# A change to a kernel

A Trainium2 kernel in raw Bass. Each change is traced through the code before it is run; then its result is given, and at the end why.

## The inputs

From the reference program:

~~~python
D_MODEL = 1024
BATCH = 1
SEQ = 256
DEPTH = 1
HEAD_DIM = 64
A_HEADS = 8
B_HEADS = 8
N_SELF_HEADS = A_HEADS + B_HEADS
W_A = A_HEADS * HEAD_DIM
W_B = B_HEADS * HEAD_DIM
MOBA_BLOCK = 256
MOBA_TOPK = 3
MOBA_Q_CHUNK = 64
Q_BLOCK = 128
DSA_KV_RANK = 256
IDX_HEADS = 8
IDX_DIM = 32
DSA_TOPK = 256
REL_BUCKETS = 32
REL_MAX_DIST = 128
X_HEADS = 4
W_X = X_HEADS * HEAD_DIM
MEM_LEN = 256
N_GROUPS = 4
EXPERTS_PER_GROUP = 8
N_EXPERTS = N_GROUPS * EXPERTS_PER_GROUP
EXPERT_TOPK = 2
D_EXPERT = 512
MOE_BLOCK = 256
EPS = 1e-6
NEG = -1e30
OFF_AQ = 0
OFF_AK = OFF_AQ + W_A
OFF_AV = OFF_AK + W_A
OFF_BQ = OFF_AV + W_A
OFF_CKV = OFF_BQ + W_B
OFF_IQ = OFF_CKV + DSA_KV_RANK
OFF_IK = OFF_IQ + IDX_HEADS * IDX_DIM
OFF_IW = OFF_IK + IDX_DIM
OFF_GA = OFF_IW + IDX_HEADS
OFF_GB = OFF_GA + D_MODEL
IN_COLS = OFF_GB + D_MODEL
kernel_name = 'hybrid_moba_dsa_hmoe_block'
_drawn_inputs = setup_inputs
def setup_inputs(seed: int = 0) -> dict:
    key = jax.random.key(seed)
    ks = jax.random.split(key, 26)
    def nrm(k, shape, scale):
        return jax.random.normal(k, shape, jnp.float32) * scale
    def gain(k, shape):
        return 1.0 + 0.02 * jax.random.normal(k, shape, jnp.float32)
    L = DEPTH
    return {
        'x': nrm(ks[0], (BATCH, SEQ, D_MODEL), 1.0),
        'mem': nrm(ks[1], (BATCH, MEM_LEN, D_MODEL), 1.0),
        'rel_bias': nrm(ks[2], (REL_BUCKETS, N_SELF_HEADS), 0.5),
        'final_norm': gain(ks[3], (D_MODEL,)),
        'norm_mix': gain(ks[4], (L, D_MODEL)),
        'w_in': nrm(ks[5], (L, D_MODEL, IN_COLS), D_MODEL ** -0.5),
        'ckv_norm': gain(ks[6], (L, DSA_KV_RANK)),
        'w_uk': nrm(ks[7], (L, DSA_KV_RANK, W_B), DSA_KV_RANK ** -0.5),
        'w_uv': nrm(ks[8], (L, DSA_KV_RANK, W_B), DSA_KV_RANK ** -0.5),
        'w_oa': nrm(ks[9], (L, W_A, D_MODEL), W_A ** -0.5),
        'w_ob': nrm(ks[10], (L, W_B, D_MODEL), W_B ** -0.5),
        'w_out': nrm(ks[11], (L, D_MODEL, D_MODEL), D_MODEL ** -0.5),
        'norm_x': gain(ks[12], (L, D_MODEL)),
        'mem_norm': gain(ks[13], (L, D_MODEL)),
        'wq_x': nrm(ks[14], (L, D_MODEL, W_X), D_MODEL ** -0.5),
        'wk_x': nrm(ks[15], (L, D_MODEL, W_X), D_MODEL ** -0.5),
        'wv_x': nrm(ks[16], (L, D_MODEL, W_X), D_MODEL ** -0.5),
        'wo_x': nrm(ks[17], (L, W_X, D_MODEL), W_X ** -0.5),
        'norm_moe': gain(ks[18], (L, D_MODEL)),
        'w_group': nrm(ks[19], (L, D_MODEL, N_GROUPS), D_MODEL ** -0.5),
        'b_group': nrm(ks[20], (L, N_GROUPS), 0.01),
        'w_router': nrm(ks[21], (L, D_MODEL, N_EXPERTS), D_MODEL ** -0.5),
        'b_router': nrm(ks[22], (L, N_EXPERTS), 0.01),
        'w1': nrm(ks[23], (L, N_EXPERTS, D_MODEL, D_EXPERT), D_MODEL ** -0.5),
        'w3': nrm(ks[24], (L, N_EXPERTS, D_MODEL, D_EXPERT), D_MODEL ** -0.5),
        'w2': nrm(ks[25], (L, N_EXPERTS, D_EXPERT, D_MODEL), D_EXPERT ** -0.5),
    }
def setup_inputs(seed=0):
    import zlib
    import numpy as np
    out = dict(_drawn_inputs(seed))
    spreads = {}
    factors = {'final_norm': 9.034,
     'ckv_norm': 4.828,
     'norm_x': 4.887,
     'mem_norm': 4.769,
     'b_group': 33.496,
     'b_router': 43.473,
     'norm_moe': 8.0}
    for name, (base, spread) in spreads.items():
        noise = np.random.default_rng([zlib.crc32(name.encode()), seed]).standard_normal(out[name].shape)
        drawn = base * np.exp(spread * noise) if base else spread * noise
        out[name] = jnp.asarray(drawn.astype(out[name].dtype))
    for name, factor in factors.items():
        out[name] = (out[name] * factor).astype(out[name].dtype)
    return out
~~~

## The kernel

This version passes the check below. Parts that the changes do not touch are left out, as marked.

~~~python
import math
from contextlib import ExitStack
import numpy as np
import concourse.bass as bass
from concourse import mybir
ALU = mybir.AluOpType
ACT = mybir.ActivationFunctionType
AX_X = mybir.AxisListType.X
F32 = mybir.dt.float32
F32R = mybir.dt.float32r
I32 = mybir.dt.int32
BF16 = mybir.dt.bfloat16
P = 128
T, D = 256, 1024
TT = T // P
# ... lines 16 to 25 left out
EXPERTS = GROUPS * PER_GROUP
# ... lines 27 to 40 left out
SHARE = P // SLOTS
STEPS = EXPERTS // SHARE
# ... lines 43 to 55 left out
TURNS = STEPS // UNROLL
TURN_CHUNKS = UNROLL * MOE_CHUNKS
ALL_UNITS = STEPS * MOE_CHUNKS
# ... lines 59 to 130 left out
def decoder_layer(nc, x, mem, rel_bias, final_norm, norm_mix, w_in, ckv_norm, w_uk, w_uv, w_oa, w_ob,
                  w_out, norm_x, mem_norm, wq_x, wk_x, wv_x, wo_x, norm_moe, w_group, b_group,
                  w_router, b_router, w1, w3, w2, consts, buckets, below, out):
    with ExitStack() as ctx:
# ... lines 135 to 150 left out
        xn = sb("xn", [P, TT, D])
# ... lines 152 to 177 left out
        logit = xn[:].rearrange("p a b -> p (a b)")[:, 0:12 * P].rearrange("p (i h c) -> p i h c", i=2, h=2)
# ... lines 179 to 191 left out
        rstd = sb("rstd", [P, 6, 2])
# ... lines 193 to 205 left out
        most_i = sb("most_i", [P, 1], I32)
        mem_sb = ga[:].rearrange("p a b -> p (a b)").rearrange("p (t d) -> p t d", t=TT)
        junk = gb
        relu = xn
# ... lines 210 to 223 left out
        xprobT = flat(xn[:]).rearrange("p (h m t) -> p h m t", h=X_HEADS, m=2)
# ... lines 225 to 236 left out
        ps = ctx.enter_context(nc.psum_tensor("ps", [P, 8, 512], F32))
# ... lines 238 to 254 left out
        xn_set = [sem(f"xn_set{t}") for t in range(TT)]
# ... lines 256 to 282 left out
        routed, most_set = sem("routed"), sem("most_set")
# ... lines 284 to 287 left out
        y_left_done, y_copied_a, y_copied_v, added = (
            sem("y_left_done"), sem("y_copied_a"), sem("y_copied_v"), sem("added"))
        summed, again_done, fsq, frstd_set, out_written = (
            sem("summed"), sem("again_done"), sem("fsq"), sem("frstd_set"), sem("out_written"))
        left_weighted, left_set = sem("left_weighted"), sem("left_set")
        var_left_set, last_half_in = sem("var_left_set"), sem("last_half_in")
        out_set = [sem(f"out_set{t}") for t in range(TT)]
# ... lines 295 to 345 left out
        def weights_landed(eng, name):
            if name == "ikw":
                eng.wait_ge(ikw_in, 16)
            elif name == "iq":
# ... lines 350 to 363 left out
        def _(sp):
# ... lines 365 to 372 left out
            def fill(name, parts):
# ... lines 374 to 377 left out
                elif c >= RING:
# ... lines 379 to 439 left out
            def load(q):
# ... lines 441 to 447 left out
                elif step == 0 and j < 8:
                    load_slice(j % 2, 0, j // 2, SLICE, ring[s], slot_in[s])
                elif step == STEPS - 1 and j in (8, 9):
# ... lines 451 to 453 left out
                elif step == STEPS - 1 and j == 10:
                    load_slice(2, step * SHARE, 2, SLICE, ring[s], slot_in[s])
                elif step == STEPS - 1 and j == 11:
# ... lines 457 to 476 left out
            for i in range(1, MOE_RING):
# ... lines 478 to 484 left out
                    chunk_done(LAST_JOB[[c for c, slot in zip(CHUNKS, CHUNK_SLOT) if slot == s][-1]])
                elif s == 3:
                    job_computed(sp, "qx1")
                elif s == 8:
                    job_computed(sp, "out3")
                elif s in (4, 5, 9):
                    job_computed(sp, "vm")
                elif s == 10:
                    sp.wait_ge(logits_done, TT)
                q = i if i < EXTRA_UNIT else i + 1
                if q in EARLY_HALF:
                    load_half(q, 1 - EARLY_HALF[q], slot_in[s])
                else:
                    load(q)
                if s == 1:
                    load_half(11, EARLY_HALF[11], early_half_in[11])
                elif s == 3:
                    weights_split(sp, "vm")
                    for early in (10, 8, 9):
                        load_half(early, EARLY_HALF[early], early_half_in[early])
            s = MOE_SLOTS[ring_place(FIRST_AGAIN) - MOE_RING]
            first_expert = FIRST_AGAIN // MOE_CHUNKS * SHARE + FIRST_AGAIN % MOE_CHUNKS
            for half in range(2):
                sp.wait_ge((half_used, chunk_used)[half], 1)
                at = slice(half * SLOT // 2, (half + 1) * SLOT // 2)
                sp.dma_start(ring[s][:, at].unsqueeze(1), expert_weights[0][:, first_expert:first_expert + 1, at]
                             ).then_inc((again_half_in, slot_in[s])[half], 16)
            for q in range(FIRST_AGAIN + 1, ALL_UNITS):
                i = ring_place(q) - MOE_RING
                sp.wait_ge(chunk_used, (i if i < EXTRA_UNIT else i + 1) + 1)
                load(q)
            sp.dma_start(fgain, final_norm.rearrange("(a d) -> a d", a=1).to_broadcast([P, D])).then_inc(fgain_in, 16)
            def load_again(turn, expert):
                for j in range(TURN_CHUNKS):
                    sp.wait_ge(chunk_used, sp.snap(turn * TURN_CHUNKS + (ALL_UNITS + j - AGAIN_RING + 1)))
                    sp.sem_inc(chunk_asked, 1)
                    e = sp.snap(expert + (j // MOE_CHUNKS * SHARE + j % SHARE))
                    s, _ = again_landed(j)
                    load_unit(j % MOE_CHUNKS // SHARE, e, s, slot_in[s])
            sp.wait_ge(most_set, 1)
            fullest = sp.value_load(most_i[0:1, 0:1], min_val=0, max_val=T)
            with sp.If(fullest > SLOTS):
                with sp.Fori(1, ROUNDS) as r:
                    with sp.If(fullest > r * SLOTS):
                        with sp.Fori(0, TURNS) as g:
                            load_again((r - 1) * TURNS + g, g * (UNROLL * SHARE))
# ... lines 531 to 540 stand in the diff
        def _(pe):
            def gains_turned():
                pe.wait_ge(gain0_in, 16)
                pe.transpose(ps[:, 1, 0:KD], gain_rows, ident[0:KD, 0:KD]).then_inc(gain0_turned, 1)
                keep_warm(1)
            def turn(src, ready, between=None):
                for t in range(TT):
                    if t and between:
                        between()
                    pe.wait_ge(ready[t], 1)
                    for b in range(4):
                        for k in range(2 * b, 2 * b + 2):
                            m = pe.transpose(turned[:, k, t * P:(t + 1) * P], src[:, t, k * P:(k + 1) * P], ident)
                        if t == TT - 1:
                            m.then_inc(turn_done, 1)
            def turn_residual(b):
                pe.wait_ge(resid_set, b + 1)
                for k in range(2 * b, 2 * b + 2):
                    for t in range(TT):
                        m = pe.transpose(turned[:, k, t * P:(t + 1) * P], x_sb[:, t, k * P:(k + 1) * P], ident)
                m.then_inc(turn_done, 1)
            h = (h_high, h_low)
            def h_ready(n):
                def ready(k):
                    if k % 2 == 0:
                        pe.wait_ge(h_low_set, 4 * n + k // 2 + 1)
                return ready
            def begin(name):
                b, n = job(name)
                if n > 1:
                    pe.wait_ge(proj_free[b], n - 1)
                return ps[:, b, :]
            def end(ins, name):
                ins.then_inc(proj_done[job(name)[0]], 1)
            def columns(name, w, src, blocks, width):
                o = begin(name)
                kk = w.shape[1]
                for i, c in enumerate(blocks):
                    for k in range(kk):
                        m = pe.matmul(o[:, i * width:(i + 1) * width], w[:, k, c * P:(c + 1) * P], src[:, k, :],
                                      start=(k == 0), stop=(k == kk - 1))
                end(m, name)
                return m
            def rows(name, w, src, tiles, c0, n):
                o = begin(name)
# ... lines 586 to 639 left out
            turn(xn, xn_set, gains_turned)
# ... lines 641 to 915 left out
            def expert_step(it, unit, slices_in=False, slices_out=False):
# ... lines 917 to 924 left out
                pe.wait_ge(sel_made, it + 1)
                pe.wait_ge(actT_copied, it + 1)
                pe.wait_ge(selwT_copied, it + 1)
                def gather():
                    for k in range(KD):
                        for t in range(TT):
                            m = pe.matmul(ps[:, 6 + k // 4, (k % 4) * P:(k % 4 + 1) * P],
                                          xn[:, t, k * P:(k + 1) * P], sel[:, t], start=(t == 0), stop=(t == TT - 1))
                        if k % 4 == 3:
                            m.then_inc(xe_done, 1)
                def gather_first(i):
                    if i:
                        pe.wait_ge(first_copied, max(i, 2))
                    for j in range(2):
                        bank, at = first_place(i, j)
                        for t in range(TT):
                            m = pe.matmul(ps[:, bank, at:at + P], xn[:, t, (2 * i + j) * P:(2 * i + j + 1) * P],
# ... lines 942 to 949 left out
                pe.wait_ge(y_copied_a, it + 1)
                pe.wait_ge(y_copied_v, it + 1)
# ... lines 952 to 967 left out
                else:
                    for matrix in range(2):
                        w = [unit(SHARE * matrix + e).rearrange("p (k n) -> p k n", k=KD) for e in range(SHARE)]
                        for k in range(KD):
                            if matrix == 0 and k % 4 == 0:
                                pe.wait_ge(xe_copied, it * 2 + k // 4 + 1)
                            for e in range(SHARE):
                                m = up_matmul(matrix, k, e, w[e][:, k, :])
                                if k == KD - 1:
                                    m.then_inc(chunk_used, 1)
                if slices_in:
                    start_sum(1, 0)
                    start_sum(1, 1)
                    counts()
                pe.wait_ge(xe_copied, it * 2 + 2)
                pe.wait_ge(sel_set, it + 1)
                for t in range(TT):
                    m = pe.transpose(ps[:, 7, t * P:(t + 1) * P], selw[:, t], ident)
                m.then_inc(selwT_done, 1)
                pe.wait_ge(act_set, it + 2)
                if slices_in:
                    pe.wait_ge(count_read, 1)
                for f in range(FC):
                    m = pe.transpose(ps[:, 6, f * P:(f + 1) * P], act_sb[:, f * P:(f + 1) * P], ident)
                m.then_inc(actT_done, 1)
                pe.wait_ge(actT_copied, it + 2)
                if slices_out:
                    w = [unit(8 + i).rearrange("p (e f n) -> p e f n", e=2, f=2) for i in range(2)]
                    for f in range(2):
                        for c in range(2):
                            for e in range(SHARE):
                                m = down_matmul(c, f, e, w[e // 2][:, e % 2, f, 512 * c:512 * c + 512])
                    m.then_inc(chunk_used, 2)
                    w = unit(10).rearrange("p (e n) -> p e n", e=SHARE)
                    for c in range(2):
                        for e in range(SHARE):
                            m = down_matmul(c, 2, e, w[:, e, 512 * c:512 * c + 512])
                    m.then_inc(chunk_used, 1)
                    w = unit(11).rearrange("p (e n) -> p e n", e=SHARE)
                    for c in range(2):
                        if c:
                            pe.wait_ge(last_half_in, 16)
                        for e in range(SHARE):
                            m = down_matmul(c, 3, e, w[:, e, 512 * c:512 * c + 512])
                        m.then_inc((y_left_done, chunk_used)[c], 1)
                else:
                    w = [unit(8 + e).rearrange("p (f n) -> p f n", f=FC) for e in range(SHARE)]
                    for c in range(2):
                        for f in range(FC):
                            for e in range(SHARE):
                                m = down_matmul(c, f, e, w[e][:, f, 512 * c:512 * c + 512])
                                if c == 1 and f == FC - 1:
                                    m.then_inc(chunk_used, 1)
# ... lines 1021 to 1029 stand in the diff
                            m.then_inc(summed, 1)
                m.then_inc(added, 1)
# ... lines 1032 to 1038 stand in the diff
                        return slot_extra
                    s, value = unit_landed(it * MOE_CHUNKS + j)
                    pe.wait_ge(slot_in[s], value)
                    if it == 0 and j in EARLY_HALF:
                        pe.wait_ge(early_half_in[j], 16)
                    elif it * MOE_CHUNKS + j == FIRST_AGAIN:
# ... lines 1045 to 1054 stand in the diff
                            for u in range(UNROLL):
                                def unit_again(j):
                                    s, value = again_landed(u * MOE_CHUNKS + j)
                                    per_turn = 16 * (TURN_CHUNKS // AGAIN_RING)
                                    pe.wait_ge(slot_in[s], (g + (r - 1) * TURNS) * per_turn + value)
# ... lines 1060 to 1065 stand in the diff
                return act.activation(junk, src, ACT.Square, accum_out=ssq[:, n, t:t + 1]).then_inc(signal, 1)
            def scaled(src, n, t):
                return act.activation(xn[:, t, :].rearrange("p (k q) -> p k q", k=KD),
                                      src.rearrange("p (q k) -> p k q", k=KD), ACT.Copy, scale=rstd[:, n, t:t + 1])
            def split_turned(n, b, g, high):
                act.wait_ge(turn_done, 4 * n + b + 1)
                for k in range(2 * b, 2 * b + 2):
                    m = act.activation(high[:, k, :], turned[:, k, :], ACT.Copy, scale=gain[:, g, k:k + 1])
                m.then_inc(h_high_set, 1)
            def split_weights(u):
                name = SPLITS[u]
                weights_landed(act, name)
                if u >= 2:
                    job_computed(act, SPLITS[u - 2])
                for src, dst in pieces(name, w_high):
                    m = act.activation(dst, src, ACT.Copy)
                m.then_inc(split_high, 1)
            def after(name):
                u = SPLITS.index(name) + 2
                if u < len(SPLITS):
                    split_weights(u)
            def copy_job(name, dst, src=None):
                o = job_computed(act, name)
                evacuates(act.activation(dst, o if src is None else src(o), ACT.Copy), name)
            for t in range(TT):
                act.wait_ge(x_in[t], 16)
                square(x_sb[:, t, :], 0, t, xn[:, t, :], squares[t])
            act.wait_ge(rstd_set[1], 1)
            act.activation(xn[:, 1, :], x_sb[:, 1, :], ACT.Copy, scale=rstd[:, 0, 1:2]).then_inc(xn_set[1], 1)
            split_weights(0)
            act.wait_ge(gain0_set, 1)
            for b in range(2, 4):
                split_turned(0, b, 0, h_high)
            split_weights(1)
            act.wait_ge(mem_in, 16)
            square(mem_sb[:, 0, :], 1, 0, junk[:, 0:4, :].rearrange("p a b -> p (a b)"), squares[0])
            copy_job("iq", iqT[:].rearrange("p a b -> p (a b)"))
            after("iq")
            o = job_computed(act, "ikw")
            act.activation(ikT[2 * IDX_DIM:3 * IDX_DIM, :], o[2 * IDX_DIM:3 * IDX_DIM, 0:T], ACT.Copy)
            act.activation(ikT[3 * IDX_DIM:, :], o[2 * IDX_DIM:3 * IDX_DIM, 0:T], ACT.Copy).then_inc(keys_set, 1)
            act.wait_ge(keys_set, 2)
            act.wait_ge(iw_scaled, 1)
            act.sem_inc(proj_free[job("ikw")[0]], 1)
            after("ikw")
# ... lines 1111 to 1113 left out
            act.activation(mem_sb[:, 0, :], mem_sb[:, 0, :], ACT.Copy, scale=rstd[:, 1, 0:1]).then_inc(mem_scaled[0], 1)
# ... lines 1115 to 1123 left out
            for t in range(TT):
                m = act.activation(ckvn[:, t, :].rearrange("p (k q) -> p k q", k=2),
                                   o[:, t * RANK:(t + 1) * RANK].rearrange("p (q k) -> p k q", k=2),
                                   ACT.Copy, scale=rstd[:, 4, t:t + 1])
# ... lines 1128 to 1132 left out
            for name, buf in (("aq", aqT), ("ak", akT)):
# ... lines 1134 to 1136 left out
                if name == "aq":
# ... lines 1138 to 1140 left out
                    for r in range(2):
                        m = act.activation(ckvT[:, r, :], o[:, r * T:(r + 1) * T], ACT.Copy, scale=gain_c[:, r:r + 1])
# ... lines 1143 to 1152 left out
            def copy_probT(n):
# ... lines 1154 to 1156 left out
                act.activation(probT[:, n % 2, 0, :], ps[:, 6, 0:3 * P], ACT.Copy).then_inc(probT_copied_a, 1)
            def copy_o(n):
                act.wait_ge(o_done, n + 1)
                dst = (oA if n < 4 else oB)[0][:, n % 4, :]
                act.activation(dst.rearrange("p (t c) -> p t c", t=TT), ps[:, 6:8, 3 * P:4 * P],
                               ACT.Copy).then_inc(o_copied, 1)
            def gate_job(branch, i):
                o = job_computed(act, f"{branch}{i}")
                buf = ga if branch == "ga" else gb
                m = act.activation(pair(buf, i), o, ACT.Tanh, scale=0.5)
                evacuates(m, f"{branch}{i}")
            def evacuate_job(name):
                if name[0] == "g":
                    gate_job(name[:2], int(name[2]))
                elif name[0] == "b":
# ... lines 1172 to 1195 left out
            for i in range(4):
                after(f"ob{i}")
                act.wait_ge(merge_added, i + 1)
                act.activation(pair(h_high, i), pair(ga, i), ACT.Copy).then_inc(merge_high, 1)
# ... lines 1200 to 1208 left out
            square(x_sb[:, 0, :], 2, 0, xn[:, 0, :], squares[0])
            split_turned(2, 3, 2, tT_high)
            after("out3")
            for c in range(2):
                copy_job(f"qx{c}", qxT[:, c, :], lambda o: o[:, 0:T])
            def cross_exp(h):
                act.wait_ge(xmax_set, h + 1)
                for t in range(TT):
                    m = act.activation(xprob[:, h, t, :], ps[:, 2 + h, t * MEM:(t + 1) * MEM], ACT.Exp,
                                       scale=qscale[:, t:t + 1], bias=xnmax[:, h, t:t + 1],
                                       accum_out=xsum[:, h, t:t + 1])
                m.then_inc(xexp_set, 1)
            def cross_copy(h):
                act.wait_ge(xpT_done, h + 1)
                act.activation(xprobT[:, h].rearrange("p a b -> p (a b)"), ps[:, 6, :], ACT.Copy).then_inc(xpT_copied_a, 1)
            cross_exp(0)
            cross_exp(1)
            cross_exp(2)
            cross_exp(3)
            cross_copy(0)
            copy_job("vm", vm.rearrange("p a b -> p (a b)"))
            cross_copy(2)
            for c in range(2):
                copy_job(f"ox{c}", oxT[:].rearrange("p a b -> p (a b)")[:, c * T:(c + 1) * T], lambda o: o[:, 0:T])
            for i in range(4):
                act.wait_ge(xturned, i + 1)
                act.activation(xT[:, 4 * (i % 2):4 * (i % 2) + 4, (i // 2) * P:(i // 2 + 1) * P],
                               ps[:, 2 + i, :].rearrange("p (k t) -> p k t", k=4), ACT.Copy).then_inc(xT_copied, 1)
                if i == 1:
                    square(x_sb[:, 0, :], 3, 0, xn[:, 0, :], squares[0])
            act.wait_ge(rstd_set[0], 4)
            scaled(x_sb[:, 0, :], 3, 0).then_inc(xn_set[0], 1)
            act.wait_ge(rstd_set[1], 4)
            scaled(x_sb[:, 1, :], 3, 1).then_inc(xn_set[1], 1)
            act.wait_ge(rexp_asked, 1)
            act.activation(rt[:, 7], rt[:, 10], ACT.Exp)
            act.activation(rt[:, 13, :, 0:GROUPS], rt[:, 12, :, 0:GROUPS], ACT.Exp).then_inc(rexp_set, 1)
            def expert_step(it):
                act.wait_ge(selwT_done, it + 2)
                act.wait_ge(added, it + 1)
                act.activation(selwT, ps[:, 7, 0:T], ACT.Copy).then_inc(selwT_copied, 1)
                act.wait_ge(chunk_used, it * MOE_CHUNKS + 8)
                act.wait_ge(act_set, it + 1)
                act.activation(silu_sb, ps[:, 4, :].rearrange("p (q f) -> p f q", f=FC), ACT.Silu).then_inc(silu_set, 1)
                act.wait_ge(y_left_done, it + 1)
# ... lines 1254 to 1284 stand in the diff
            def mark(ins):
                steps[0] += 1
                ins.then_inc(dve_step, 1)
            def then(ins):
                mark(ins)
                dve.wait_ge(dve_step, steps[0])
            def wait_marked():
                dve.wait_ge(dve_step, steps[0])
            def square(src, n, junk):
                dve.tensor_tensor_reduce(junk, src, src, 1.0, 0.0, ALU.mult, ALU.add,
                                         ssq[:, n, 1:2]).then_inc(squares[1], 1)
            def split_turned(i, b, g, high, low):
                if i == 0 and b < 2:
                    dve.wait_ge(h_first_set, b + 1)
                else:
                    dve.wait_ge(h_high_set, 4 * i + b - 1)
                for k in range(2 * b, 2 * b + 2):
                    m = dve.scalar_tensor_tensor(low[:, k, :], turned[:, k, :], gain[:, g, k:k + 1],
                                                 high[:, k, :].bitcast(F32), ALU.mult, ALU.subtract)
                m.then_inc(h_low_set, 1)
            def after(name):
                u = SPLITS.index(name) + 2
                if u < len(SPLITS) and SPLITS[u] not in POOL_LOW:
                    low_weights(dve, SPLITS[u])
            dve.memset(score[:, 0:P], 0.0).then_inc(zeros_set, 1)
            dve.memset(half[:], -0.5).then_inc(half_set, 1)
            dve.memset(wanted[:], -TAKEN)
            dve.wait_ge(rstd_set[0], 1)
            dve.tensor_scalar(xn[:, 0, :], x_sb[:, 0, :], rstd[:, 0, 0:1], None, ALU.mult).then_inc(xn_set[0], 1)
            dve.wait_ge(gain0_turned, 1)
            dve.tensor_copy(gain[:, 0, :], ps[:, 1, 0:KD]).then_inc(gain0_set, 1)
            dve.wait_ge(gain0_set, 1)
            for b in range(2):
                dve.wait_ge(turn_done, b + 1)
                for k in range(2 * b, 2 * b + 2):
                    m = dve.tensor_scalar(h_high[:, k, :], turned[:, k, :], gain[:, 0, k:k + 1], None, ALU.mult)
                m.then_inc(h_first_set, 1)
            low_weights(dve, SPLITS[0])
            for b in range(4):
                split_turned(0, b, 0, h_high, h_low)
            low_weights(dve, SPLITS[1])
            dve.wait_ge(tab_in, 48)
            dve.wait_ge(biasrow_done, 1)
            dve.tensor_tensor(bias_rows, ps[0:2 * HEADS, 7, 0:3 * P], below_sb, ALU.add).then_inc(biasrow_set, 1)
            dve.wait_ge(mem_in, 16)
# ... lines 1330 to 1332 left out
            dve.tensor_scalar(iwT, o[3 * IDX_DIM:IKW, 0:T], IDX_HEADS ** -0.5 * IDX_DIM ** -0.5, None,
                              ALU.mult).then_inc(iw_scaled, 1)
# ... lines 1335 to 1337 left out
            dve.tensor_scalar(mem_sb[:, 1, :], mem_sb[:, 1, :], rstd[:, 1, 1:2], None, ALU.mult).then_inc(mem_scaled[1], 1)
# ... lines 1339 to 1342 left out
            for b in range(2):
                dve.wait_ge(relu_set, b + 1)
                for h in range(4):
                    if b + h:
                        wait_marked()
                    for t in range(TT):
                        seg = slice(0, P) if t == 0 else slice(P, 3 * P)
                        first = const[:, K_CAUSAL:K_CAUSAL + 3 * P][:, seg]
                        m = dve.scalar_tensor_tensor(score[:, seg], relu4[:, h, seg], iw[:, t, 4 * b + h:4 * b + h + 1],
                                                     first if b + h == 0 else score[:, seg], ALU.mult, ALU.add)
# ... lines 1353 to 1374 left out
            then(dve.tensor_scalar(unpicked[:], score[:], TAKEN / 2, NEG, ALU.is_gt, ALU.mult))
            def logits(n):
# ... lines 1377 to 1383 left out
                dve.scalar_tensor_tensor(buf[:, :, P:3 * P], ps[:, b0:b0 + 2, P:3 * P], SCALE,
                                         bias[:, 2 * n:2 * n + 2, :], ALU.mult, ALU.add)
                dve.scalar_tensor_tensor(buf[:, :, 0:P], ps[:, b0:b0 + 2, 0:P], SCALE,
                                         bias[:, 2 * n:2 * n + 2, P:T], ALU.mult, ALU.add).then_inc(s_read, 1)
# ... lines 1388 to 1392 left out
            def normalise(n):
                dve.wait_ge(exp_set, n + 1)
                then(dve.reciprocal(erec[:, n, :], esum[:, n, :]))
                for h in range(2):
                    for t in range(TT):
                        m = dve.tensor_scalar(logit[:, n % 2, h, segs[t]], logit[:, n % 2, h, segs[t]],
                                              erec[:, n, 2 * h + t:2 * h + t + 1], None, ALU.mult)
# ... lines 1400 to 1413 left out
            def evacuate_a(name):
                if name and name[:2] == "oa":
                    o = job_computed(dve, name)
                    part_a = pair(ga, int(name[2]))
                    evacuates(dve.tensor_tensor(part_a, o, part_a, ALU.mult), name)
# ... lines 1419 to 1439 left out
            for i in range(4):
                o = job_computed(dve, f"ob{i}")
                evacuates(dve.tensor_tensor(pair(gb, i), o, pair(gb, i), ALU.mult), f"ob{i}")
# ... lines 1443 to 1456 left out
            dve.tensor_tensor(w_rt[:], w_rt[:], gain[:, 4, :].unsqueeze(2).to_broadcast([P, KD, N_RT]),
                              ALU.mult).then_inc(router_set, 1)
# ... lines 1459 to 1465 left out
            square(x_sb[:, 1, :], 2, xn[:, 1, :])
# ... lines 1467 to 1470 left out
            dve.tensor_scalar(qscale[:], rstd[:, 2, :], SCALE, None, ALU.mult).then_inc(qscale_set, 1)
            dve.wait_ge(qscale_set, 1)
            def cross_max(h):
# ... lines 1474 to 1476 left out
                dve.tensor_tensor(xnmax[:, h, :], xnmax[:, h, :], qscale[:], ALU.mult).then_inc(xmax_set, 1)
            def cross_normalise(h):
                dve.wait_ge(xexp_set, h + 1)
                then(dve.reciprocal(xrec[:, h, :], xsum[:, h, :]))
                for t in range(TT):
                    m = dve.tensor_scalar(xprob[:, h, t, :], xprob[:, h, t, :], xrec[:, h, t:t + 1], None, ALU.mult)
# ... lines 1483 to 1498 left out
            square(x_sb[:, 1, :], 3, xn[:, 1, :])
            dve.memset(rt[:, 0, :, 0:8], 2 * NEG)
            for t in range(TT):
                dve.wait_ge(rstd_set[t], 4)
                dve.wait_ge(logits_done, t + 1)
                m = dve.scalar_tensor_tensor(rl[:, t, :], ps[:, 6 + t, P:P + N_RT], rstd[:, 3, t:t + 1], b_rt[:],
                                             ALU.mult, ALU.add)
# ... lines 1506 to 1533 left out
            def read_counts():
# ... lines 1535 to 1537 left out
                dve.tensor_copy(most_i[:], most[:]).then_inc(most_set, 1)
            def finish_routing():
# ... lines 1540 to 1542 left out
                then(dve.tensor_tensor(rt[:, 6], rt[:, 7], chosen[:], ALU.mult))
                then(dve.tensor_reduce(rs[:, 1, :], rt[:, 6], AX_X, ALU.add))
                then(dve.tensor_tensor(rs[:, 2, :], rs[:, 0, :], rs[:, 1, :], ALU.mult))
                then(dve.reciprocal(rs[:, 3, :], rs[:, 2, :]))
                then(dve.tensor_tensor(weight, rt[:, 6], rs[:, 3, :].unsqueeze(2).to_broadcast([P, TT, EXPERTS]),
                                       ALU.mult))
            slots = const[:, K_SLOT:K_SLOT + SLOTS].unsqueeze(1).unsqueeze(1).to_broadcast([P, TT, SHARE, SLOTS])
            def expert_step(it, experts, r, first=False):
                if first:
                    dve.wait_ge(rank_done, 1)
                else:
                    dve.wait_ge(moved, r + 1)
                dve.wait_ge(selwT_done, it + 1)
                dve.tensor_tensor(sel, (rank if first else place)[:, :, experts].unsqueeze(3)
                                  .to_broadcast([P, TT, SHARE, SLOTS]), slots, ALU.is_equal).then_inc(sel_made, 1)
                if first:
                    dve.tensor_copy(place, rank).then_inc(moved, 1)
                    for j in range(2):
                        dve.wait_ge(first_done, j + 1)
                        bank, at = first_place(0, j)
                        dve.tensor_tensor(xeT[:, j, :], ps[:, bank, at:at + P],
                                          gain[:, 3, j:j + 1].to_broadcast([P, P]), ALU.mult).then_inc(first_copied, 1)
                    for i in range(1, 4):
                        dve.wait_ge(first_done, i + 2)
                        at = i // 2 * 2 * P
                        dve.tensor_tensor(xeT[:, 2 * i:2 * i + 2, :],
                                          ps[:, 6 + i % 2, at:at + 2 * P].rearrange("p (k s) -> p k s", k=2),
                                          gain[:, 3, 2 * i:2 * i + 2].unsqueeze(2).to_broadcast([P, 2, P]),
                                          ALU.mult).then_inc(first_copied, 1)
                        if i == 1:
                            finish_routing()
                dve.wait_ge(sel_made, it + 1)
                dve.tensor_tensor(selw, sel, weight[:, :, experts].unsqueeze(3).to_broadcast([P, TT, SHARE, SLOTS]),
                                  ALU.mult).then_inc(sel_set, 1)
                if first:
                    read_counts()
                for b in range(0 if first else 2):
                    dve.wait_ge(xe_done, it * 2 + b + 1)
                    dve.tensor_tensor(xeT[:, 4 * b:4 * b + 4, :], ps[:, 6 + b, :].rearrange("p (k s) -> p k s", k=4),
                                          gain[:, 3, 4 * b:4 * b + 4].unsqueeze(2).to_broadcast([P, 4, P]),
                                      ALU.mult).then_inc(xe_copied, 1)
                dve.wait_ge(silu_set, it + 1)
                dve.wait_ge(actT_done, it + 1)
                dve.tensor_tensor(act_sb, ps[:, 5, :].rearrange("p (q f) -> p f q", f=FC),
                                  silu_sb.rearrange("p (f q) -> p f q", f=FC), ALU.mult).then_inc(act_set, 1)
                dve.wait_ge(actT_done, it + 2)
                dve.tensor_copy(actT.rearrange("p f s -> p (f s)"), ps[:, 6, :]).then_inc(actT_copied, 1)
                dve.wait_ge(chunk_used, it * MOE_CHUNKS + MOE_CHUNKS)
                dve.wait_ge(added, it + 1)
                dve.tensor_copy(y_sb[:, 512:1024], ps[:, 5, :]).then_inc(y_copied_v, 1)
# ... lines 1593 to 1603 stand in the diff
                        with dve.Fori(0, TURNS) as g:
                            for u in range(UNROLL):
# ... lines 1606 to 1617 stand in the diff
        def _(pool):
            steps = [0]
            def inverse_rms(n, t, width, signal):
                steps[0] += 1
                pool.tensor_scalar(var[:, n, t], ssq[:, n, t], 1.0 / width, EPS, ALU.mult, ALU.add).then_inc(pool_step, 1)
                pool.wait_ge(pool_step, steps[0])
                pool.tensor_tensor(rstd[:, n, t], var[:, n, t], half[:, t], ALU.pow).then_inc(signal, 1)
            def of_d_model(n):
                for t in range(TT):
                    pool.wait_ge(squares[t], n + 1)
                    inverse_rms(n, slice(t, t + 1), D, rstd_set[t])
            pool.wait_ge(half_set, 1)
            of_d_model(0)
            of_d_model(1)
            pool.wait_ge(csq_done, 2)
            inverse_rms(4, slice(0, 2), RANK, crstd_set)
            pool.wait_ge(exact_in, 16)
            pool.tensor_scalar(exact[:], exact_rows, 1.0, 0.0, ALU.mult, ALU.add).then_inc(exact_set, 1)
            def finish_gates(buf, branch):
                for i in range(4):
                    job_evacuated(pool, f"{branch}{i}")
                pool.tensor_scalar(buf[:], buf[:], 0.5, 0.5, ALU.mult, ALU.add).then_inc(gates_set, 1)
            finish_gates(ga, "ga")
            finish_gates(gb, "gb")
# ... lines 1642 to 1652 stand in the diff
                                   ALU.add).then_inc(pool_step, 1)
                pool.wait_ge(pool_step, steps[0])
                pool.tensor_tensor(rstd[:, 5, t:t + 1], var[:, 5, t:t + 1], half[:, t:t + 1], ALU.pow).then_inc(frstd_set, 1)
NAMES = ["x", "mem", "rel_bias", "final_norm", "norm_mix", "w_in", "ckv_norm", "w_uk", "w_uv", "w_oa", "w_ob",
         "w_out", "norm_x", "mem_norm", "wq_x", "wk_x", "wv_x", "wo_x", "norm_moe", "w_group", "b_group",
         "w_router", "b_router", "w1", "w3", "w2"]
def kernel(**inputs):
    import concourse.bacc as bacc
    from concourse.bass_utils import run_bass_kernel_spmd
    nc = bacc.Bacc("TRN2", target_bir_lowering=False, num_devices=1, dynamic_dma_scratch_size=1024)
    arrays = {name: np.ascontiguousarray(inputs[name]) for name in NAMES}
    arrays["consts"], arrays["buckets"], arrays["below"] = shape_constants()
    args = [nc.dram_tensor(f"in_{n}", a.shape, mybir.dt.from_np(a.dtype), kind="ExternalInput").ap()
            for n, a in arrays.items()]
    out = nc.dram_tensor("out", (1, T, D), F32, kind="ExternalOutput").ap()
    decoder_layer(nc, *args, out)
    r = run_bass_kernel_spmd(nc, [{f"in_{n}": a for n, a in arrays.items()}], core_ids=[0])
    return r.results[0]["out"]
~~~

## The check

Each version is built for the chip and then run in the instruction-level simulator with its race detector on. The run must end, and the outputs must be finite and agree with the reference within bounds. A version can fail by a data race, a semaphore race, a deadlock, NaN or inf, wrong values, a read of memory that it has not written, or a refusal by the build. The simulator fills memory that was never written with NaN and refuses most reads of bytes that still belong to an earlier tile.

## Change 1, to the kernel above

~~~diff
--- before.py
+++ after.py
@@ -531,10 +531,12 @@
             out_v = out[0].rearrange("(t p) d -> p t d", p=P)
             for t in range(TT):
                 for c in range(2):
-                    if c:
-                        sp.wait_ge(out_set[t], 1)
+                    if t == 0:
+                        sp.wait_ge(out_set[0], c + 1)
+                    elif c:
+                        sp.wait_ge(out_set[1], 1)
                     else:
-                        sp.wait_ge(left_set, t + 1)
+                        sp.wait_ge(left_set, 1)
                     sp.dma_start(out_v[:, t, 512 * c:512 * c + 512], xn[:, t, 512 * c:512 * c + 512]).then_inc(out_written, 16)
             sp.wait_ge(out_written, 16 * 2 * TT)
         @block.tensor
@@ -1021,9 +1023,10 @@
                         if c == 0:
                             m.then_inc(y_left_done, 1)
                 pe.wait_ge(selwT_copied, it + 2)
-                for c in range(2):
-                    pe.wait_ge((y_copied_a, y_copied_v)[c], it + 2)
-                    for t in range(TT):
+                for t in range(TT):
+                    for c in range(2):
+                        if t == 0:
+                            pe.wait_ge((y_copied_a, y_copied_v)[c], it + 2)
                         m = pe.matmul(ps[:, 2 * t + c, :], selwT[:, t * P:(t + 1) * P], y_sb[:, 512 * c:512 * c + 512],
                                       start=False, stop=True, skip_group_check=True)
                         if slices_out and c + t < 2:
@@ -1032,7 +1035,7 @@
             for signal in (added, actT_done, selwT_done):
                 pe.sem_inc(signal, 1)
             pe.sem_inc(xe_done, 2)
-            for it in range(STEPS):
+            def first_round(it):
                 def unit(j):
                     if it * MOE_CHUNKS + j == EXTRA_UNIT:
                         pe.wait_ge(extra_in, 16)
@@ -1045,10 +1048,13 @@
                         pe.wait_ge(again_half_in, 16)
                     return ring[s]
                 expert_step(it, unit, slices_in=(it == 0), slices_out=(it == STEPS - 1))
+            for it in range(STEPS - 1):
+                first_round(it)
                 if it == 0:
                     pe.wait_ge(most_set, 1)
                     fullest = pe.value_load(most_i[0:1, 0:1], min_val=0, max_val=T)
             with pe.If(fullest > SLOTS):
+                first_round(STEPS - 1)
                 with pe.Fori(1, ROUNDS) as r:
                     with pe.If(fullest > r * SLOTS):
                         with pe.Fori(0, TURNS) as g:
@@ -1060,6 +1066,8 @@
                                     return ring[s]
                                 expert_step((g + r * TURNS) * UNROLL + u, unit_again)
                 pe.matmul(ps[0:1, 6, 0:1], ident[:, 0:1], ident[:, 0:1], start=True, stop=True).then_inc(again_done, 1)
+            with pe.Else():
+                first_round(STEPS - 1)
         @block.scalar
         def _(act):
             def square(src, n, t, junk, signal):
@@ -1254,31 +1262,33 @@
                 act.activation(y_sb[:, 0:512], ps[:, 4, :], ACT.Copy).then_inc(y_copied_a, 1)
             for signal in (selwT_copied, y_copied_a):
                 act.sem_inc(signal, 1)
-            for it in range(STEPS):
+            for it in range(STEPS - 1):
                 expert_step(it)
                 if it == 0:
                     act.wait_ge(most_set, 1)
                     fullest = act.value_load(most_i[0:1, 0:1], min_val=0, max_val=T)
             with act.If(fullest > SLOTS):
+                expert_step(STEPS - 1)
                 with act.Fori(1, ROUNDS) as r:
                     with act.If(fullest > r * SLOTS):
                         with act.Fori(0, TURNS) as g:
                             for u in range(UNROLL):
                                 expert_step((g + r * TURNS) * UNROLL + u)
                 act.wait_ge(again_done, 1)
-            for c in range(2):
-                for t in range(TT):
+            with act.Else():
+                expert_step(STEPS - 1)
+            for t in range(TT):
+                for c in range(2):
                     if c and t:
                         act.wait_ge(added, STEPS + 1)
                     else:
-                        act.wait_ge(summed, 2 * c + t + 1)
+                        act.wait_ge(summed, 2 * t + c + 1)
                     rest = xn[:, t, 512:1024] if c else x_sb[:, 0, 512 * t:512 * t + 512]
                     act.activation(rest, ps[:, 2 * t + c, :], ACT.Square,
                                    accum_out=(ssq, ssq_left)[c == 0][:, 5 * c, t:t + 1]).then_inc(fsq, 1)
-            for t in range(TT):
-                act.wait_ge(frstd_set, t + 1)
-                act.wait_ge(left_weighted, t + 1)
-                act.activation(xn[:, t, 0:512], xn[:, t, 0:512], ACT.Copy, scale=rstd[:, 5, t:t + 1]).then_inc(left_set, 1)
+            act.wait_ge(frstd_set, 2)
+            act.wait_ge(left_weighted, 2)
+            act.activation(xn[:, 1, 0:512], xn[:, 1, 0:512], ACT.Copy, scale=rstd[:, 5, 1:2]).then_inc(left_set, 1)
         @block.vector
         def _(dve):
             steps = [0]
@@ -1593,11 +1603,15 @@
             for signal in (actT_copied, y_copied_v, act_set):
                 dve.sem_inc(signal, 1)
             dve.sem_inc(xe_copied, 2)
-            for it in range(STEPS):
+            def first_round(it):
                 expert_step(it, slice(it * SHARE, it * SHARE + SHARE), 0, first=(it == 0))
-            dve.wait_ge(most_set, 1)
-            fullest = dve.value_load(most_i[0:1, 0:1], min_val=0, max_val=T)
+            for it in range(STEPS - 1):
+                first_round(it)
+                if it == 0:
+                    dve.wait_ge(most_set, 1)
+                    fullest = dve.value_load(most_i[0:1, 0:1], min_val=0, max_val=T)
             with dve.If(fullest > SLOTS):
+                first_round(STEPS - 1)
                 with dve.Fori(1, ROUNDS) as r:
                     with dve.If(fullest > r * SLOTS):
                         dve.tensor_scalar(place, place, -float(SLOTS), None, ALU.add).then_inc(moved, 1)
@@ -1606,12 +1620,17 @@
                                 e0 = dve.snap(g * (UNROLL * SHARE) + u * SHARE)
                                 expert_step((g + r * TURNS) * UNROLL + u, bass.ds(e0, SHARE), r)
                 dve.wait_ge(again_done, 1)
+            with dve.Else():
+                first_round(STEPS - 1)
             dve.wait_ge(fgain_in, 16)
             for t in range(TT):
-                dve.wait_ge(fsq, t + 1)
+                dve.wait_ge(summed, 2 * t + 1)
                 dve.tensor_tensor(xn[:, t, 0:512], ps[:, 2 * t, :], fgain[:, 0:512], ALU.mult).then_inc(left_weighted, 1)
             for t in range(TT):
                 dve.wait_ge(frstd_set, t + 1)
+                if t == 0:
+                    dve.wait_ge(left_weighted, 1)
+                    dve.tensor_scalar(xn[:, 0, 0:512], xn[:, 0, 0:512], rstd[:, 5, 0:1], None, ALU.mult).then_inc(out_set[0], 1)
                 dve.scalar_tensor_tensor(xn[:, t, 512:1024], ps[:, 2 * t + 1, :], rstd[:, 5, t:t + 1],
                                          fgain[:, 512:1024], ALU.mult, ALU.mult).then_inc(out_set[t], 1)
         @block.gpsimd
@@ -1642,11 +1661,10 @@
             of_d_model(2)
             of_d_model(3)
             for t in range(TT):
-                pool.wait_ge(fsq, t + 1)
+                pool.wait_ge(fsq, 2 * t + 1)
                 pool.tensor_scalar(var_left[:, t:t + 1], ssq_left[:, 0, t:t + 1], 1.0 / D, EPS, ALU.mult,
                                    ALU.add).then_inc(var_left_set, 1)
-            for t in range(TT):
-                pool.wait_ge(fsq, TT + t + 1)
+                pool.wait_ge(fsq, 2 * t + 2)
                 pool.wait_ge(var_left_set, t + 1)
                 steps[0] += 1
                 pool.tensor_scalar(var[:, 5, t:t + 1], ssq[:, 5, t:t + 1], 1.0 / D, var_left[:, t:t + 1], ALU.mult,
~~~

### Trace

1. The diff, hunk by hunk.
- SP tail: `out_set[0]` is waited at 1 and then 2, `left_set` at 1, `out_set[1]` at 1. These gate the four output DMAs from `xn`.
- PE sum: the loop order becomes t outer, c inner over banks `2 * t + c`. The `y_copied_a`/`y_copied_v` waits are kept for t == 0 only.
- PE rounds: steps 0 to STEPS-2 run before the If, and the last step is built in both the If and a new Else.
- ACT: the same If/Else split. The squares run t outer with `summed` at `2 * t + c + 1`. Only tile 1's left half is scaled here.
- DVE: the same split, with `value_load` moved to after step 0. The left weighting waits on `summed` instead of `fsq`. Tile 0's left half is scaled by a new `tensor_scalar` that increments `out_set[0]`.
- Pool: the `fsq` waits become `2 * t + 1` and `2 * t + 2` in one loop.

2. SP. For t=0, c=0 the DMA needs `out_set[0] >= 1`. That increment rides on the new `tensor_scalar` over `xn[:, 0, 0:512]`, which DVE issues before the `scalar_tensor_tensor` that brings the value to 2. VectorE's queue is strict FIFO by the Trainium skill's page on the PSUM buffer, and each increment fires on its own instruction's completion, so value 1 means the left half and value 2 both halves. For t=1, `left_set` reaches 1 from ACT's one remaining scale and `out_set[1]` reaches 1 from DVE. The final count is 16 * 4, as the last wait asks. SP closes.

3. PE sum. In the last step the order is (t,c) = (0,0), (0,1), (1,0), (1,1), which is banks 0, 1, 2, 3. `if slices_out and c + t < 2` increments `summed` on the first three, giving 1, 2, 3, and `m.then_inc(added, 1)` marks the fourth. Bank 0 is complete at 1, bank 1 at 2, bank 2 at 3. Could bank 2 be written without `y_sb` ready? Both y waits were passed in t=0 on the same queue, so it could not.

4. Branch structure. EXPERTS is 4 * 8 = 32, SHARE is 4 for the four experts that a step's units and slices use, and STEPS is 8. Steps 0 to 6 are common; step 7 is in one branch or the other on PE, ACT and DVE alike. `fullest` comes from the same `most_i`, so the engines agree. DVE's early load follows `most_set`, incremented by `read_counts()` in step 0, and waits for it explicitly. Could the Python counter `steps[0]` be advanced twice by tracing two branches? A non-first DVE `expert_step` calls neither `mark` nor `then`, so it is unchanged. In the If, the `place` subtraction still follows step 7. Some PE lines inside `expert_step` are left out and are not judged.

5. ACT and Pool counts. ACT's squares finish in order (0,0), (0,1), (1,0), (1,1), so `fsq` is 1, 2, 3, 4. Pool t=0 reads `ssq_left` at 1 and `ssq` at 2; t=1 reads them at 3 and 4. ACT waits `summed` 1, 2, 3 and then `added >= STEPS + 1`; `added` starts with 1 from `pe.sem_inc`, so eight steps give 9. No count is short and no cycle appears: Pool needs only ACT, and DVE's `frstd_set` needs Pool.

6. SBUF hazards in the tail. DVE's weighting writes `xn[:, t, 0:512]`. PE gathers of `xn` precede the sums in program order and matmuls complete in order, so `summed >= 1` covers them. In the If branch `again_done` covers later gathers. ACT's scratch goes to `x_sb[:, 0, ...]` for c=0 and `xn[:, t, 512:1024]` for c=1, disjoint from the weighting. DVE overwrites `xn[:, t, 512:1024]` after `frstd_set >= t + 1`, hence after `fsq >= 2t + 2`. The new `tensor_scalar` reads `xn[:, 0, 0:512]` after `left_weighted >= 1`, the first weighting's own increment. ACT's scale of tile 1 waits `left_weighted` 2 and `frstd_set` 2. All bytes are ordered, and the SBUF operands are legal on VectorE.

7. PSUM reads in the tail. Which engines read bank 0? ACT: `act.activation(rest, ps[:, 2 * t + c, :], ACT.Square, ...)` after `summed >= 1`. DVE: `dve.tensor_tensor(xn[:, t, 0:512], ps[:, 2 * t, :], fgain[:, 0:512], ...)` after `dve.wait_ge(summed, 2 * t + 1)`, which is also `summed >= 1`. Both cover all 128 partitions and 512 columns. Formerly DVE waited `fsq >= t + 1`, the completion of that very square. As the old square wrote only `x_sb` and `ssq_left`, that wait ordered no SBUF data; it kept the two engines apart in the bank. Its replacement orders DVE only after PE.

8. Does another line restore the order? DVE's preceding waits are `fgain_in`, a load independent of ACT, and step 7's own waits, the last being `added`/`chunk_used` before its copy from bank 5; none follows the square. ACT's preceding wait is likewise unrelated to DVE's weighting. Both engines finish their y copies before PE starts the sums, so both sit at `summed >= 1` and start together. For t=1 both wait at `summed >= 3` on bank 2, again with nothing between them. In the If branch both pass `again_done` and head for bank 0 too. The Trainium skill's PSUM page says a ScalarE read and a VectorE read of one bank and quadrant at once raise a collision and mostly return wrong data.

9. The other late PSUM pair, bank `2 * t + 1`, is read by ACT's c=1 square and by DVE after `frstd_set`, which descends from `fsq >= 2t + 2`. That pair stays ordered.

10. Weighing. Counts, branches and SBUF accesses close. What remains is an unordered ACT and DVE access to banks 0 and 2, met on the normal schedule since one semaphore value releases both. Both are reads, so values alone could come out right if the detector counts only conflicts with a write; that is the main doubt. The forecast is a PSUM bank conflict reported as a race on bank 0 at the tail.

Verdict before the run: it fails with a data race (chance of passing: 30 in 100).

### Result

The version failed with a data race.

~~~text
PsumBankConflict: PSUM bank conflict (core 0): Activation READ(ps) and the earlier DVE READ(ps) both use PSUM bank 0, partitions 0-31, and nothing orders them: the earlier instruction is DVE instruction #354 and engine Activation is only synchronized with DVE instructions through #352.
Prior Instruction I-5586 : DVE TensorTensor wait:S[summed]>=1 out=[dt.float32@xn_set:[[2048, 128], [1, 512]]] in=[dt.float32@ps_set:[[4096, 128], [1, 512]], dt.float32@slot_extra_set:[[4096, 128], [1, 512]]] op=AluOpType.mult  update:S[left_weighted]++1
Current Instruction I-4747 : ACT Activation wait:S[summed]>=1 out=[dt.float32@x_sb_set:[[2048, 128], [1, 512]], dt.float32@ssq_left_set:[[2, 128], [1, 1]]] in=[dt.float32@ps_set:[[4096, 128], [1, 512]], 0, 1, 0] func=ActivationFunctionType.Square  update:S[fsq]++1
~~~

## Trying a fix

Step 7 found this fault. DVE I-5586 is the t=0 weighting and Activation I-4747 the bank 0 square, both released by `summed` >= 1. DVE instruction #354 lies beyond the ordered #352. A repair can wait for the square: `fsq` at `2 * t + 1`, covering bank 2 too.

~~~diff
--- before.py
+++ after.py
@@ -1625,5 +1625,5 @@
             dve.wait_ge(fgain_in, 16)
             for t in range(TT):
-                dve.wait_ge(summed, 2 * t + 1)
+                dve.wait_ge(fsq, 2 * t + 1)
                 dve.tensor_tensor(xn[:, t, 0:512], ps[:, 2 * t, :], fgain[:, 0:512], ALU.mult).then_inc(left_weighted, 1)
             for t in range(TT):
~~~

The squares on banks 0 and 2 raise `fsq` to 1 and 3, so each weighting follows both the square and, through it, the PE sum. ACT's squares wait only for PE, so no cycle arises, and no increment changes. The old `t + 1` would give 2 for bank 2, one square short. The remaining risk is a fault hidden behind this one, perhaps in the branches or in the two counts of `out_set[0]`. Chance of passing: 87 in 100.

The patched version passed the check.

The patched version passed, so the run confirms that nothing else behind the bank 0 conflict fails the check; it was not run on a chip. The patch cures the fault on banks 0 and 2 with one wait. It gives up the overlap of each left weighting with the same tile's first square, and keeps the reordered sums, the branch split and the scaling of tile 0 on DVE.

## Why change 1 failed

The deciding rule is in the Trainium skill's PSUM page: ScalarE and VectorE must not access one bank and quadrant together, reads included. That page measured error 1004 and mostly wrong read data, so on a chip the squares and the weightings could be wrong where the reads overlap (this kernel was not run there). Before the change, `fsq >= t + 1` counted each tile's left square, because both left squares came first.

The trace in hindsight. Steps 7 and 8 decided it. The run settles the doubt in step 10, since the detector counts a read against a read.

Step 8 is false in "Both engines finish their y copies before PE starts the sums". Of the two y copies, the bank 0 sum needs only `y_copied_a`; `y_copied_v` is waited at c = 1, after the matmul that brings `summed` to 1 has been issued. DVE may still be on its copy then, so it does not follow that both engines "start together" on bank 0; the two reads are unordered all the same.

Step 4's SHARE of 4 and STEPS of 8 lean on left-out constants and do not bear on the fault. The patched version passed with the branch split as the change wrote it.

To carry over. When a change swaps a wait on another reader's completion for a wait on the producer, check whether the old wait kept ScalarE and VectorE apart in one quadrant of one PSUM bank, even if both only read.
